# A change to a kernel

A Trainium2 kernel in raw Bass. Each change is traced through the code before it is run; then its result is given, and at the end why.

## The inputs

From the reference program:

~~~python
D_MODEL = 1024
BATCH = 1
SEQ = 512
DEPTH = 1
N_HEADS = 8
N_KV = 2
GQ = N_HEADS // N_KV
HD = 64
Q_WIDTH = N_HEADS * HD
KV_WIDTH = N_KV * HD
WINDOW = 128
BLK = 128
N_FGROUPS = 4
FG_DIM = 128
F_WIDTH = N_FGROUPS * FG_DIM
N_BUCKETS = 32
MAX_DIST = 128
D_FF = 2816
EPS = 1e-6
NEG = -1e30
IN_WIDTH = Q_WIDTH + 2 * KV_WIDTH + F_WIDTH + 2 * D_MODEL
kernel_name = "hybrid_window_gqa_fnet_gated_macaron"
_drawn_inputs = setup_inputs
def setup_inputs(seed: int = 0) -> dict:
    key = jax.random.key(seed)
    ks = jax.random.split(key, 20)
    f32 = jnp.float32
    def w(k, shape, fan_in):
        return jax.random.normal(k, shape, f32) * (fan_in ** -0.5)
    def gain(k, shape):
        return 1.0 + 0.02 * jax.random.normal(k, shape, f32)
    return {
        "x": jax.random.normal(ks[0], (BATCH, SEQ, D_MODEL), f32),
        "g_ffn1": gain(ks[1], (DEPTH, D_MODEL)),
        "w_up1": w(ks[2], (DEPTH, D_MODEL, 2 * D_FF), D_MODEL),
        "w_down1": w(ks[3], (DEPTH, D_FF, D_MODEL), D_FF),
        "g_mix": gain(ks[4], (DEPTH, D_MODEL)),
        "w_in": w(ks[5], (DEPTH, D_MODEL, IN_WIDTH), D_MODEL),
        "b_gate": 0.01 * jax.random.normal(ks[6], (DEPTH, 2 * D_MODEL), f32),
        "sink": 0.5 * jax.random.normal(ks[7], (DEPTH, N_HEADS), f32),
        "rel_bias": 0.5 * jax.random.normal(ks[8], (N_BUCKETS, N_HEADS), f32),
        "w_branch_a": w(ks[9], (DEPTH, Q_WIDTH, D_MODEL), Q_WIDTH),
        "w_branch_b": w(ks[10], (DEPTH, F_WIDTH, D_MODEL), F_WIDTH),
        "w_out": w(ks[11], (DEPTH, D_MODEL, D_MODEL), D_MODEL),
        "g_ffn2": gain(ks[12], (DEPTH, D_MODEL)),
        "w_up2": w(ks[13], (DEPTH, D_MODEL, 2 * D_FF), D_MODEL),
        "w_down2": w(ks[14], (DEPTH, D_FF, D_MODEL), D_FF),
        "g_final": gain(ks[15], (D_MODEL,)),
    }
def setup_inputs(seed=0):
    import zlib
    import numpy as np
    out = dict(_drawn_inputs(seed))
    spreads = {}
    factors = {'g_ffn1': 6.11,
     'g_mix': 7.208,
     'b_gate': 64.0,
     'sink': 8.0,
     'g_ffn2': 7.717,
     'g_final': 8.168}
    for name, (base, spread) in spreads.items():
        noise = np.random.default_rng([zlib.crc32(name.encode()), seed]).standard_normal(out[name].shape)
        drawn = base * np.exp(spread * noise) if base else spread * noise
        out[name] = __import__('jax').numpy.asarray(drawn.astype(out[name].dtype))
    for name, factor in factors.items():
        out[name] = (out[name] * factor).astype(out[name].dtype)
    return out
~~~

## The kernel

This version passes the check below. Parts that the changes do not touch are left out, as marked.

~~~python
from contextlib import ExitStack
import numpy as np
import concourse.bass as bass
from concourse import mybir
F32 = mybir.dt.float32
F32R = mybir.dt.float32r
ACT = mybir.ActivationFunctionType
ALU = mybir.AluOpType
P = 128
SEQ, D_MODEL, D_FF = 512, 1024, 2816
N_HEADS, N_KV, HD = 8, 2, 64
GQ = N_HEADS // N_KV
BLK = WINDOW = 128
N_BUCKETS, MAX_DIST = 32, 128
N_FGROUPS, FG_DIM = 4, 128
Q_WIDTH, KV_WIDTH, F_WIDTH = N_HEADS * HD, N_KV * HD, N_FGROUPS * FG_DIM
EPS, NEG = 1e-6, -1e30
DK = D_MODEL // P
FK = D_FF // P
TB = SEQ // P
SLOTS = 4
BANKS = 4
DOWN_TILES = [list(range(14, 20)), list(range(2, 8)), list(range(8, 14)), [0, 1, 20, 21]]
DOWN_PARTS = [len(tiles) for tiles in DOWN_TILES]
assert sorted(sum(DOWN_TILES, [])) == list(range(FK)) and len(DOWN_PARTS) == SLOTS
DIRECT = 4
VECTOR_SUMS = 2
PAIRS = FK - DIRECT
assert DIRECT % 2 == 0 and PAIRS % 2 == 0
UP_GRANULES = 2 * DIRECT + SLOTS * PAIRS
G_UP = [0, None]
G_DOWN = [UP_GRANULES, None]
G_F = G_DOWN[0] + SLOTS * DK
G_K = G_F + N_FGROUPS
G_V, G_Q = G_K + 1, G_K + 2
G_B = G_Q + GQ
G_A = G_B + 2 * DK
G_OUT = G_A + 2 * DK
G_UP[1] = G_OUT + DK
G_DOWN[1] = G_UP[1] + UP_GRANULES
G_WIN = [g + 2 * DIRECT for g in G_UP]
G_END = G_DOWN[1] + SLOTS * DK
O_UP = [0, None]
O_DOWN = [2 * DIRECT, None]
O_F = O_DOWN[0] + DK
O_K = O_F
O_V, O_Q = O_K + 1, O_K + 2
O_B = O_Q + GQ
O_A = O_B + 2 * DK
O_OUT = O_A + 2 * DK
# ... lines 51 to 53 left out
B_SUM, B_RSTD = [4, 0, 4, 4], [5, 1, 5]
B_F, B_POS, B_COS, B_SIN, B_VT = [4, 5, 6, 7], [4, 5], 6, 7, 3
B_S = 4
B_PT, B_O = [2, 6], 3
B_B = [0, 1, 7]
HALF = SEQ // 2
T_B11, T_2, T_B21, T_4, T_1, T_3, T_B22, T_B12 = range(8)
T_HI_ORDER = [T_B11, T_1, T_B21, T_2, T_4, T_3, T_B22]
T_LO_ORDER = [T_B11, T_2, T_B21, T_4, T_1, T_3, T_B22]
HK = DK // 2
G0, G1, G2, G3 = range(4)
W_X, W_Y = [4, 5], [6, 7]
CONV = [7, 8, 9, 1, 2, 3, 4, 5, 6, 0, 10]
NHALF = SEQ // 2
TP = TB // 2
CH_AT = 2 * TP * NHALF
TABLE = CH_AT + 2 * FG_DIM
C_ALL, S_ODD, S_EVEN = slice(P, P + NHALF + 2), slice(0, P), slice(P + NHALF + 1, 2 * NHALF)
FILL = 8
X_SCALAR = [("h", 0), ("w", 0), ("h", 1), ("c", 0), ("h", 2), ("h", 3), ("h", 4), ("h", 5), ("h", 6), ("h", 7),
            ("w", 1), ("s", 0), ("s", 1), ("s", 2), ("s", 3), ("w", 2), ("w", 3), ("w", 4), ("d", 0), ("w", 5)]
X_VECTOR = [("h", 0), ("w", 0), ("x", 0), ("h", 1), ("h", 2), ("h", 3), ("h", 4), ("h", 5), ("h", 6), ("h", 7),
            ("x", 6), ("w", 1), ("x", 1), ("x", 2), ("x", 3), ("x", 4), ("x", 5), ("x", 7), ("v", 0), ("w", 2),
            ("w", 3), ("w", 4), ("d", 0), ("w", 5)]
NREL = 2 * WINDOW + 1
ROWS = 4 * DK + 2 * DK
def t5_buckets():
    rel = np.arange(-WINDOW, WINDOW + 1)
    half = N_BUCKETS // 2
    max_exact = half // 2
    n = np.abs(rel)
    n_safe = np.maximum(n, 1).astype(np.float32)
    large = max_exact + (np.log(n_safe / max_exact) / np.log(MAX_DIST / max_exact)
                         * (half - max_exact)).astype(np.int32)
    large = np.minimum(large, half - 1)
    return (rel > 0).astype(np.int32) * half + np.where(n < max_exact, n, large)
# ... lines 90 to 103 left out
def window(nb):
    blocks = [TB - 1 - j for j in (nb + 1, nb, nb - 1) if 0 <= j < TB]
    return blocks, blocks[0] - (TB - 2 - nb)
MIXER_TENSOR = """
# ... lines 108 to 125 left out
MIXER_SCALAR = """
# ... lines 127 to 135 left out
MIXER_VECTOR = """
# ... lines 137 to 151 left out
def mixer_schedule(order):
    words = [step.split() for step in order.replace("\n", " ").split(";") if step.strip()]
    return [(kind, *map(int, numbers)) for kind, *numbers in words]
def granule_tiles(g):
    for down in G_DOWN:
        if down <= g < down + SLOTS * DK:
            return DOWN_PARTS[(g - down) % SLOTS]
    if G_B <= g < G_A and (g - G_B) % SLOTS >= 2 or G_A <= g < G_OUT and (g - G_A) % 2:
        return GQ
    return DK
def landed(g):
    return 16 * (g // SLOTS + 1 - PAIRS * sum(g >= down for down in G_DOWN))
def window_count(q, group):
    if group == G3:
        return SLOTS * (q + 1) - (q == PAIRS - 1)
    if group == G0:
        return SLOTS * q - 1 if q else 0
    return SLOTS * q + group
def turn_index(u, b):
    return sum(len(window(v // N_KV)[0]) for v in range(u)) + b
def build(nc, io):
# ... lines 173 to 179 left out
    bias_rows = nc.dram_tensor("bias_rows", [N_HEADS, SEQ], F32, kind="Internal").ap()
    with ExitStack() as ctx:
        base = 16512
        at = [base]
        TILE_AT = SEQ * 4
        def place(name, shape, dt, offset=None):
            here = at[0] if offset is None else offset
            size = int(np.prod(shape[1:])) * 4
            t = nc.alloc_sbuf_tensor_at(name, shape, dt, offset=here)
            if offset is None:
                at[0] = here + (size + 31) // 32 * 32
            return t, here, (size + 31) // 32 * 32
# ... lines 192 to 257 left out
        def reuse(name, shape, dt):
            t, where, size = place(name, shape, dt, here[0])
            here[0] += size
            assert here[0] <= act_end
            return t, where
# ... lines 263 to 283 left out
        banks = [ctx.enter_context(nc.psum_tensor(f"bank{i}", [P, SEQ], F32)) for i in range(8)]
        def sem(name):
            return ctx.enter_context(nc.semaphore(name))
# ... lines 287 to 296 left out
        w_hi_ready, h_hi_ready, sq_ready = sem("w_hi_ready"), sem("h_hi_ready"), sem("sq_ready")
# ... lines 298 to 317 left out
        mixed, m_lo_ready, scaled_dve = sem("mixed"), sem("m_lo_ready"), sem("scaled_dve")
        w_used, turned, bias_done = sem("w_used"), sem("turned"), sem("bias_done")
        gain_turned = sem("gain_turned")
        sum_done, rstd_done, v_turned = sem("sum_done"), sem("rstd_done"), sem("v_turned")
# ... lines 322 to 332 left out
        def tile(t, m):
            if isinstance(m, int):
                return t[:, m * SEQ:(m + 1) * SEQ]
            return t[:, bass.ds(m * SEQ, SEQ)]
        def h_of(n):
            return (h_hi, h_lo) if n == NORM_MIX else (hf_hi, hf_lo)
        def z_bank(r, p):
            return (O_DOWN[r] + p) % BANKS
        def pair_slot(r, group):
            return (G_WIN[r] + group) % SLOTS
        def halves(ap):
            return ap.rearrange("p (b t) -> p b t", b=2)
        def x_bank(m):
            return [2, 3, 4, 5, 6, 7, 1, 2][m]
        def uv_of(i):
            return uv_t[:, i, :] if i < 3 else ub_t[:, :]
        def group_of_four(t, slot, kk):
            return t[:, slot, N_FGROUPS * kk:N_FGROUPS * (kk + 1), :].rearrange("p f n -> p (f n)")
        def half_rows(v):
            return slice(v * HD, (v + 1) * HD)
        q_of = [qo_hi, qo_lo]
        def last_bank(h):
            return (O_DOWN[1] + DK - 1 + h) % BANKS
        def gain(n, m):
            if isinstance(m, int):
                return consts[:, n * DK + m:n * DK + m + 1]
            return consts[:, bass.ds(m + n * DK, 1)]
        @block.sync
        def _(sp):
            def load(g, dst, src, it=0, n=0):
                if g >= SLOTS or n:
                    sp.wait_ge(w_lo_ready, g - SLOTS + 1 + n * it)
                sp.dma_start(dst, src).then_inc(raw_landed[g % SLOTS], 16)
            def up(r, it, j, n=0):
                g = G_UP[r] + j
                col = it * (2 * P) + (j // 2) * P + (j % 2) * D_FF
                cols = slice(col, col + P) if isinstance(it, int) else bass.ds(sp.snap(col), P)
                load(g, raw[:, g % SLOTS, :, :], w_up[r][:, :, cols], it, n)
            def window_loads(r, q, it=0):
                if q == 1:
                    sp.wait_ge(w_lo_ready, G_WIN[r])
                elif q:
                    sp.wait_ge(w_lo_ready, G_WIN[r] + window_count(q - 2, G1) + 1 + 2 * SLOTS * it)
                for a, group, at_, row in ((0, G0, 0, 0), (0, G1, 0, HK), (1, G1, HK, HK), (1, G3, HK, 0)):
                    col = (DIRECT + q) * P + a * D_FF + 2 * P * it
                    cols = slice(col, col + P) if isinstance(it, int) else bass.ds(sp.snap(col), P)
                    sp.dma_start(pair_raw[q % 2][:, pair_slot(r, group), at_:at_ + HK, :],
                                 w_up[r][:, row:row + HK, cols]).then_inc(pair_landed[q % 2], 16)
            def down(r, m, j, n=0):
                g = G_DOWN[r] + j
                cols = slice(m * P, (m + 1) * P) if isinstance(m, int) else bass.ds(sp.snap(m * P), P)
                if j < SLOTS - 1:
                    k0, nk = DOWN_TILES[j][0], DOWN_PARTS[j]
                    load(g, raw[:, g % SLOTS, 0:nk, :], w_down[r][:, k0:k0 + nk, cols], m, n)
                else:
                    k0, k1 = DOWN_TILES[j][0], DOWN_TILES[j][2]
                    load(g, raw[:, g % SLOTS, 2:4, :], w_down[r][:, k1:k1 + 2, cols], m, n)
                    cols = slice(m * P, (m + 1) * P) if isinstance(m, int) else bass.ds(sp.snap(m * P), P)
                    sp.dma_start(raw[:, g % SLOTS, 0:2, :], w_down[r][:, k0:k0 + 2, cols]).then_inc(down_second, 16)
# ... lines 392 to 397 left out
            for r in range(2):
# ... lines 399 to 405 left out
                if r == 1:
                    sp.wait_ge(w_used, G_UP[1])
                window_loads(r, 0)
                window_loads(r, 1)
# ... lines 410 to 461 left out
        def _(act):
            def copy(dst, src, scale=1.0):
                return nc.scalar.activation(dst, src, ACT.Copy, scale=scale)
            def split_hi(g, it=0, n=0):
                s, static = g % SLOTS, isinstance(it, int)
                nk = granule_tiles(g + n * it if static else g)
                act.wait_ge(raw_landed[s], landed(g) + 4 * n * it)
                if static and G_Q <= g + n * it < G_Q + GQ:
                    act.wait_ge(q_second[g + n * it - G_Q], 16)
                full = g + n * it if static else g
                for r, at_down in enumerate(G_DOWN):
                    if at_down <= full < at_down + SLOTS * DK and g % SLOTS == SLOTS - 1:
                        turn_ = (full - at_down) // SLOTS + (0 if static else it * (n // SLOTS))
                        act.wait_ge(down_second, turn_ * 16 + (16 * (DK * r + 1)))
                at_a = g - G_A if not static or n == 0 else g + n * it - G_A
                if 0 <= at_a < 2 * DK and at_a % 2:
                    turn_ = at_a // SLOTS + (0 if static else it)
                    act.wait_ge(a_second[at_a % SLOTS // 2], 16 * turn_ + 16)
                if g >= SLOTS:
                    act.wait_ge(w_used, g - SLOTS + 1 + n * it)
                copy(w_hi[:, s, 0:nk, :], raw[:, s, 0:nk, :]).then_inc(w_hi_ready, 1)
            def square_free(n, m):
                if not isinstance(m, int) or m >= 3:
                    act.wait_ge(sum_added, m + ((DK - 1) * (n - 1) - 2))
            def residual(n, m, odd, first=False):
                if n < NORM_FINAL:
                    copy(tile(h_of(n)[0], m), tile(xT, m), scale=gain(n, m)).then_inc(h_hi_ready, 1)
                else:
                    copy(gate_t[odd][:, :], tile(xT, m), scale=gain(n, m)).then_inc(h_hi_ready, 1)
                square(tile(xT, m), odd, first)
            def square(src, odd, first):
                nc.scalar.activation(ssum[:, :] if first else sq[:, odd, :], src, ACT.Square).then_inc(sq_ready, 1)
# ... lines 494 to 504 left out
            def diagonal_hi(n):
                act.wait_ge(rinv_ready, n + 1)
                for t in range(TB):
                    last = copy(diag_hi[:, t * P:(t + 1) * P], ident[:, :], scale=rinv[:, t:t + 1])
                last.then_inc(diag_hi_ready, 1)
            def x_hi(m):
                act.wait_ge(turned, m + 1)
                copy(tile(hf_hi, m), banks[x_bank(m)][:, :], scale=gain(NORM_FFN1, m)).then_inc(h_hi_ready, 1)
            def constants():
                act.wait_ge(bias_done, 1)
                copy(consts[:, DK:ROWS], banks[1][:, 0:ROWS - DK]).then_inc(consts_ready, 1)
                act.wait_ge(fills_ready, 3)
                copy(bias_row[:, P - 1:P - 1 + NREL], banks[1][0:N_HEADS, ROWS:ROWS + NREL]).then_inc(row_ready, 1)
                act.wait_ge(consts_ready, 1)
            def x_square(t):
                if t == 0:
                    for c in range(4):
                        act.wait_ge(x_landed[c], 16)
                else:
                    act.wait_ge(rows_squared, t)
                nc.scalar.activation(sq[:, :, :].rearrange("p a b -> p (a b)"), x_rows[:, t, :], ACT.Square,
                                     accum_out=row_squares[:, t:t + 1]).then_inc(rows_squared, 1)
# ... lines 527 to 537 left out
            def direct_hi(r, j):
                split_hi(G_UP[r] + j)
            def silu(r, d):
                act.wait_ge(out_read, O_UP[r] + 2 * d + 1)
                nc.scalar.activation(gate_t[d % 2][:, :], gate_t[d % 2][:, :], ACT.Silu).then_inc(silu_ready, 1)
            def direct_pairs(r):
                if r == 1:
                    direct_hi(r, 4)
                    diagonal_hi(NORM_FFN2)
                    direct_hi(r, 5)
                silu(r, 0)
                direct_hi(r, 6)
                silu(r, 1)
                direct_hi(r, 7)
                t_rounded(r, T_B11)
                if r == 0:
                    act.wait_ge(row_ready, 1)
                    act.dma_start(bias_rows, bias_row[:, :]).then_inc(bias_stored, 16)
                t_rounded(r, T_1)
                t_rounded(r, T_B21)
                group_hi(r, 0, G0)
                t_rounded(r, T_2)
                silu(r, 2)
                group_hi(r, 0, G1)
                t_rounded(r, T_4)
                t_rounded(r, T_3)
                silu(r, 3)
                group_hi(r, 0, G2)
                t_rounded(r, T_B22)
            def t_rounded(r, t):
                act.wait_ge(normed, 2 * HK * r + (HK if t in (T_B11, T_1) else 2 * HK))
                if t in (T_1, T_2, T_4, T_3):
                    act.wait_ge(t_formed, 4 * r + 1 + [T_1, T_2, T_4, T_3].index(t))
                copy(t_hi[:, t, :, :], t_sum[:, t, :, :]).then_inc(t_hi_ready, 1)
            def group_hi(r, q, group, it=0):
                slot = pair_slot(r, group)
                nk = HK if group == G3 else DK
                if group == G0:
                    act.wait_ge(s2_ready, PAIRS * r + q + 1 + 2 * it)
                elif group == G1:
                    act.wait_ge(pair_landed[q % 2], 64 * (PAIRS // 2 * r + q // 2 + 1) + 64 * it)
                elif group == G2:
                    act.wait_ge(s13_ready, 2 * (PAIRS * r + q + 1) + 4 * it)
                else:
                    act.wait_ge(s4_ready, PAIRS * r + q + 1 + 2 * it)
                count = G_WIN[r] + window_count(q, group)
                act.wait_ge(w_used, count - SLOTS + 1 + (1 if q == 1 and group == G0 else 0) + 2 * SLOTS * it)
                copy(w_hi[:, slot, 0:nk, :], pair_raw[q % 2][:, slot, 0:nk, :]).then_inc(w_hi_ready, 1)
            def first_product(r, q, it=0):
                act.wait_ge(p1_done, PAIRS * r + q + 1 + 2 * it)
                if q >= 2:
                    act.wait_ge(u3_ready, PAIRS * r + q - 1 + 2 * it)
                copy(p1_t[:, q % 2, :], banks[W_X[q % 2]][:, 0:HALF]).then_inc(p1_ready, 1)
            def silu_c11(r, q, it=0):
                act.wait_ge(c11_done, PAIRS * r + q + 1 + 2 * it)
                if q == 0:
                    act.wait_ge(product_ready, DIRECT * (r + 1))
                if q >= 2:
                    act.wait_ge(win_ready, PAIRS * r + q - 1 + 2 * it)
                nc.scalar.activation(gate_t[q % 2][:, 0:HALF], banks[W_X[q % 2]][:, 0:HALF],
                                     ACT.Silu).then_inc(c11_read, 1)
            def silu_c12(r, q, it=0):
                act.wait_ge(c12_ready, PAIRS * r + q + 1 + 2 * it)
                nc.scalar.activation(gate_t[q % 2][:, HALF:SEQ], gate_t[q % 2][:, HALF:SEQ],
                                     ACT.Silu).then_inc(gates_ready, 1)
            def pair_frame(r, q, it=0):
                group_hi(r, q, G2, it) if q else None
                first_product(r, q, it)
                group_hi(r, q + 1, G0, it)
                if q:
                    silu_c12(r, q - 1, it)
                group_hi(r, q, G3, it)
                silu_c11(r, q, it)
                group_hi(r, q + 1, G1, it)
            def a_rounded(r, c):
                tiles = slice(2 * c * SEQ, (2 * c + 2) * SEQ)
                if c < 6:
                    act.wait_ge(w_used, G_WIN[r] + window_count(PAIRS - 1, [G0, G0, G1, G1, G2, G2][c]) + 1)
                elif c == 6:
                    act.wait_ge(w_used, G_DOWN[r] + 1)
                else:
                    act.wait_ge(w_lo_ready, G_WIN[r] + window_count(PAIRS - 2, G3) + 1)
                if 2 * c + 1 >= DIRECT:
                    act.wait_ge(win_ready, PAIRS * r + 2 * c + 2 - DIRECT)
                else:
                    act.wait_ge(product_ready, DIRECT * r + 2 * c + 2)
                copy(a_hi[:, tiles], a_t[:, tiles]).then_inc(a_hi_ready, 1)
            def last_pair(r):
                q, g = PAIRS - 1, G_DOWN[r]
                group_hi(r, q, G2)
                a_rounded(r, CONV[0])
                first_product(r, q)
                a_rounded(r, CONV[1])
                silu_c12(r, q - 1)
                group_hi(r, q, G3)
                split_hi(g)
                a_rounded(r, CONV[2])
                a_rounded(r, CONV[3])
                silu_c11(r, q)
                split_hi(g + 1)
                for i in (4, 5, 6):
                    a_rounded(r, CONV[i])
                split_hi(g + 2)
                for i in (7, 8, 9):
                    a_rounded(r, CONV[i])
                silu_c12(r, q)
                act.wait_ge(w_used, g + 1)
                split_hi(g + 3)
                a_rounded(r, CONV[10])
            def turned_rows(m, odd):
                act.wait_ge(y_turned, m + 1)
                dst = y_rows[:, :, m * P:(m + 1) * P] if isinstance(m, int) else y_rows[:, :, bass.ds(m * P, P)]
                copy(dst, banks[6 + odd][:, :].rearrange("p (t d) -> p t d", t=TB)).then_inc(y_rows_ready, 1)
            def ffn_down(r, it, first=False, last=False, n=2 * SLOTS):
                for j in range(2):
                    g, m = G_DOWN[r] + SLOTS * j, 2 * it + j
                    ahead = not (r == 1 and last and j == 1)
                    if ahead:
                        for i in range(3):
                            split_hi(g + SLOTS + i, it, n)
                    if r == 1 and not (first and j == 0):
                        turned_rows(m - 1, 1 - j)
                    if not ahead:
                        break
                    nrm = NORM_MIX if r == 0 else NORM_FINAL
                    square_free(nrm, m)
                    act.wait_ge(out_read, O_DOWN[r] + j + 1 + 2 * it)
                    residual(nrm, m, j, first and j == 0)
                    if ahead:
                        split_hi(g + SLOTS + 3, it, n)
            for r in range(2):
                direct_pairs(r)
                pair_frame(r, 0)
                with act.Fori(0, PAIRS // 2 - 1) as it:
                    pair_frame(r, 1, it)
                    pair_frame(r, 2, it)
                last_pair(r)
                if r == 0:
                    act.wait_ge(consts_ready, 1)
                ffn_down(r, 0, first=True)
                with act.Fori(1, DK // 2 - 1) as it:
# ... lines 679 to 778 left out
                def mix(pair, n=SLOTS):
                    for i in range(2):
                        m = 2 * pair + i
                        split_hi(G_A + 2 * i + SLOTS, pair, n)
                        act.wait_ge(out_read, O_A + 2 * i + 1 + n * pair)
                        b = 4 * DK
                        b_gate = consts[:, b + m:b + m + 1] if isinstance(m, int) else consts[:, bass.ds(m + b, 1)]
                        nc.scalar.activation(gate_t[i][:, :], gate_t[i][:, :], ACT.Sigmoid,
                                             bias=b_gate).then_inc(gate_ready, 1)
                        split_hi(G_A + 2 * i + 1 + SLOTS, pair, n)
                        act.wait_ge(mixed, m + 1)
                        copy(tile(m_hi, m), up_t[i][:, :]).then_inc(m_hi_ready, 1)
# ... lines 791 to 817 left out
        def _(dve):
            vec = nc.vector
            def split_lo(g, it=0, n=0):
                s = g % SLOTS
                nk = granule_tiles(g + n * it if isinstance(it, int) else g)
                dve.wait_ge(w_hi_ready, g + 1 + n * it)
                vec.tensor_tensor(w_lo[:, s, 0:nk, :], raw[:, s, 0:nk, :], w_hi[:, s, 0:nk, :].bitcast(F32),
                                  ALU.subtract).then_inc(w_lo_ready, 1)
            def lo(dst, full, hi):
                return vec.tensor_tensor(dst, full, hi.bitcast(F32), ALU.subtract)
            def new_h_lo(n, m):
                dve.wait_ge(h_hi_ready, m + (DK * n + 1))
                hi_t, lo_t = h_of(n)
                vec.scalar_tensor_tensor(out=tile(lo_t, m), in0=tile(xT, m), scalar=gain(n, m),
                                         in1=tile(hi_t, m).bitcast(F32), op0=ALU.mult,
                                         op1=ALU.subtract).then_inc(h_lo_ready, 1)
            def norm_factors(n):
                mean(n)
                diagonal(n)
                factors(n)
            def diagonal(n):
                dve.wait_ge(rinv_ready, n + 1)
                dve.wait_ge(diag_hi_ready, n + 1)
                for t in range(TB):
                    block = slice(t * P, (t + 1) * P)
                    last = vec.scalar_tensor_tensor(out=diag_lo[:, block], in0=ident[:, :], scalar=rinv[:, t:t + 1],
                                                    in1=diag_hi[:, block].bitcast(F32), op0=ALU.mult, op1=ALU.subtract)
                last.then_inc(diag_lo_ready, 1)
            def factors(n):
                dve.wait_ge(rstd_done, n + 1)
                vec.tensor_copy(rstd[:, :], banks[B_RSTD[n]][:, :]).then_inc(rstd_ready, 1)
                dve.wait_ge(rstd_ready, n + 1)
            def mean(n, blocks=(0, TB), nth=0):
                t0, t1 = blocks
                dve.wait_ge(sum_done, n + nth)
                vec.tensor_scalar(var[:, t0:t1], banks[B_SUM[n]][:, 2 * t0:2 * t1:2], 1.0 / D_MODEL, EPS, ALU.mult,
                                  ALU.add).then_inc(var_ready, 1)
# ... lines 855 to 874 left out
            def direct_lo(r, j):
                split_lo(G_UP[r] + j)
            def gate(r, d):
                dve.wait_ge(w_used, G_UP[r] + 2 * d + 1)
                vec.tensor_tensor(gate_t[d % 2][:, :], banks[(O_UP[r] + 2 * d) % BANKS][:, :], rstd[:, :],
                                  ALU.mult).then_inc(out_read, 1)
            def up(r, d):
                dve.wait_ge(w_used, G_UP[r] + 2 * d + 2)
                vec.tensor_tensor(up_t[d % 2][:, :], banks[(O_UP[r] + 2 * d + 1) % BANKS][:, :], rstd[:, :],
                                  ALU.mult).then_inc(out_read, 1)
            def swish(r, d):
                dve.wait_ge(out_read, O_UP[r] + 2 * d + 2)
                dve.wait_ge(silu_ready, DIRECT * r + d + 1)
                vec.tensor_tensor(tile(a_t, d), gate_t[d % 2][:, :], up_t[d % 2][:, :],
                                  ALU.mult).then_inc(product_ready, 1)
            def direct_pairs(r):
# ... lines 891 to 920 left out
                t_rest(r, T_B21)
                group_lo(r, 0, G0)
                gate(r, 3)
                t_rest(r, T_4)
                group_lo(r, 0, G1)
                t_rest(r, T_1)
                sums(r, 1)
                up(r, 3)
                group_lo(r, 0, G2)
                t_rest(r, T_3)
                u2(r, 0)
                group_lo(r, 1, G0)
                t_rest(r, T_B22)
                swish(r, 3)
            def normed_h(n, m):
                left, right = (T_B11, T_B12) if m < HK else (T_B21, T_B22)
                dst = t_sum[:, left:right + 1:right - left, m % HK, :]
                vec.scalar_tensor_tensor(out=dst, in0=halves(tile(xT, m)), scalar=gain(n, m), in1=halves(rstd[:, :]),
                                         op0=ALU.mult, op1=ALU.mult).then_inc(normed, 1)
            def t_difference(r, i):
                to, one, two = ((T_1, T_B12, T_B11), (T_2, T_B22, T_1), (T_4, T_B21, T_2), (T_3, T_B22, T_B12))[i]
                dve.wait_ge(normed, 2 * HK * r + (HK if to == T_1 else 2 * HK))
                if i in (1, 2):
                    dve.wait_ge(t_formed, 4 * r + i)
                vec.tensor_tensor(t_sum[:, to, :, :], t_sum[:, one, :, :], t_sum[:, two, :, :],
                                  ALU.subtract).then_inc(t_formed, 1)
            def t_rest(r, t):
                users = {T_B11: 1, T_1: 2, T_2: 3, T_B21: 3, T_4: 3, T_3: 4, T_B22: 4}
                dve.wait_ge(t_formed, 4 * r + users[t])
                dve.wait_ge(t_hi_ready, len(T_HI_ORDER) * r + T_HI_ORDER.index(t) + 1)
                lo(t_lo[:, t, :, :], t_sum[:, t, :, :], t_hi[:, t, :, :]).then_inc(t_lo_ready, 1)
            def sums(r, q, it=0):
                blk = pair_raw[q % 2]
                a11, a22 = blk[:, pair_slot(r, G0), 0:HK, :], blk[:, pair_slot(r, G1), HK:DK, :]
                a21, s13 = blk[:, pair_slot(r, G3), HK:DK, :], blk[:, pair_slot(r, G2), :, :]
                dve.wait_ge(pair_landed[q % 2], 64 * (PAIRS // 2 * r + q // 2 + 1) + 64 * it)
                vec.tensor_tensor(s13[:, HK:DK, :], a11, a21, ALU.subtract).then_inc(s13_ready, 1)
                vec.tensor_tensor(s13[:, 0:HK, :], a21, a22, ALU.add).then_inc(s13_ready, 1)
                if isinstance(it, int) and q < VECTOR_SUMS:
                    a12, s2 = blk[:, pair_slot(r, G1), 0:HK, :], blk[:, pair_slot(r, G0), HK:DK, :]
                    dve.wait_ge(s13_ready, 2 * (PAIRS * r + q) + 1)
                    vec.tensor_tensor(s2, a22, s13[:, HK:DK, :], ALU.subtract).then_inc(s2_ready, 1)
                    dve.wait_ge(s2_ready, PAIRS * r + q + 1)
                    vec.tensor_tensor(blk[:, pair_slot(r, G3), 0:HK, :], a12, s2, ALU.subtract).then_inc(s4_ready, 1)
            def group_lo(r, q, group, it=0):
                slot = pair_slot(r, group)
                nk = HK if group == G3 else DK
                if group == G1:
                    dve.wait_ge(s4_ready, PAIRS * r + q + 1 + 2 * it)
                dve.wait_ge(w_hi_ready, G_WIN[r] + window_count(q, group) + 1 + 2 * SLOTS * it)
                vec.tensor_tensor(w_lo[:, slot, 0:nk, :], pair_raw[q % 2][:, slot, 0:nk, :],
                                  w_hi[:, slot, 0:nk, :].bitcast(F32), ALU.subtract).then_inc(w_lo_ready, 1)
            def u2(r, q, it=0):
                dve.wait_ge(p1_ready, PAIRS * r + q + 1 + 2 * it)
                dve.wait_ge(w_used, G_WIN[r] + window_count(q, G0) + 1 + 2 * SLOTS * it)
                vec.tensor_tensor(u2_t[:, q % 2, :], banks[W_Y[q % 2]][:, 0:HALF], p1_t[:, q % 2, :],
                                  ALU.add).then_inc(u2_ready, 1)
            def c2(r, q, it=0):
                dve.wait_ge(w_used, G_WIN[r] + window_count(q, G2) + 1 + 2 * SLOTS * it)
                vec.tensor_tensor(u3_t[:, :], banks[W_Y[q % 2]][:, 0:HALF], p1_t[:, q % 2, :],
                                  ALU.add).then_inc(u3_ready, 1)
                dve.wait_ge(u3_ready, PAIRS * r + q + 1 + 2 * it)
                vec.tensor_tensor(halves(up_t[q % 2][:, :]), halves(banks[z_bank(r, q % 2)][:, :]),
                                  u3_t[:, :].unsqueeze(1).broadcast_to([P, 2, HALF]), ALU.add).then_inc(z_read, 1)
            def c12(r, q, it=0):
                dve.wait_ge(u2_ready, PAIRS * r + q + 1 + 2 * it)
                dve.wait_ge(w_used, G_WIN[r] + window_count(q, G3) + 1 + (q == PAIRS - 1) + 2 * SLOTS * it)
                vec.tensor_tensor(gate_t[q % 2][:, HALF:SEQ], banks[z_bank(r, q % 2)][:, HALF:SEQ], u2_t[:, q % 2, :],
                                  ALU.add).then_inc(c12_ready, 1)
            def swiglu(r, q, it=0):
                dve.wait_ge(z_read, PAIRS * r + q + 1 + 2 * it)
                dve.wait_ge(gates_ready, PAIRS * r + q + 1 + 2 * it)
                dve.wait_ge(c11_read, PAIRS * r + q + 1 + 2 * it)
                vec.tensor_tensor(tile(a_t, DIRECT + q + 2 * it), gate_t[q % 2][:, :], up_t[q % 2][:, :],
                                  ALU.mult).then_inc(win_ready, 1)
            def pair_frame(r, q, it=0):
                if q:
                    c2(r, q - 1, it)
                    sums(r, q + 1, it)
                    group_lo(r, q, G2, it)
                if q:
                    u2(r, q, it)
                    c12(r, q - 1, it)
                    group_lo(r, q + 1, G0, it)
                group_lo(r, q, G3, it)
                if q:
                    swiglu(r, q - 1, it)
                group_lo(r, q + 1, G1, it)
            def a_rest(r, i):
                tiles = slice(2 * CONV[i] * SEQ, (2 * CONV[i] + 2) * SEQ)
                dve.wait_ge(a_hi_ready, len(CONV) * r + i + 1)
                lo(a_lo[:, tiles], a_t[:, tiles], a_hi[:, tiles]).then_inc(a_lo_ready, 1)
            def last_pair(r):
                q, g = PAIRS - 1, G_DOWN[r]
                c2(r, q - 1)
                group_lo(r, q, G2)
                a_rest(r, 0)
                u2(r, q)
                a_rest(r, 1)
                c12(r, q - 1)
                group_lo(r, q, G3)
                swiglu(r, q - 1)
                split_lo(g)
                a_rest(r, 2)
                c2(r, q)
                a_rest(r, 3)
                split_lo(g + 1)
                for i in (4, 5, 6):
                    a_rest(r, i)
                split_lo(g + 2)
                a_rest(r, 7)
                a_rest(r, 8)
                c12(r, q)
                a_rest(r, 9)
                swiglu(r, q)
                split_lo(g + 3)
                a_rest(r, 10)
            def residual(n, m, o, scale, it=0, per=0):
                vec.scalar_tensor_tensor(out=tile(xT, m), in0=banks[o % BANKS][:, :], scalar=scale, in1=tile(xT, m),
                                         op0=ALU.mult, op1=ALU.add).then_inc(out_read, 1)
            def ffn_down(r, it, last=False, n=2 * SLOTS):
                nrm = NORM_MIX if r == 0 else NORM_FINAL
                for j in range(2):
                    g, o, m = G_DOWN[r] + SLOTS * j, O_DOWN[r] + j, 2 * it + j
                    ahead = not (r == 1 and last and j == 1)
                    if not ahead:
                        break
                    for i in range(3):
                        split_lo(g + SLOTS + i, it, n)
                    dve.wait_ge(w_used, g + SLOTS + n * it)
                    residual(nrm, m, o, 0.5)
                    if nrm < NORM_FINAL:
                        dve.wait_ge(out_read, o + 1 + 2 * it)
                        new_h_lo(nrm, m)
                    split_lo(g + SLOTS + 3, it, n)
            for r in range(2):
                direct_pairs(r)
                pair_frame(r, 0)
                with dve.Fori(0, PAIRS // 2 - 1) as it:
                    pair_frame(r, 1, it)
                    pair_frame(r, 2, it)
                last_pair(r)
                with dve.Fori(0, DK // 2 - 1) as it:
                    ffn_down(r, it)
                ffn_down(r, DK // 2 - 1, last=True)
                if r == 1:
                    break
                for step in mixer_schedule(MIXER_VECTOR):
                    kind = step[0]
                    if kind == "f":
                        grp = step[1]
                        if grp == N_FGROUPS - 1:
                            for t in range(TP):
                                if t == 0:
                                    dve.wait_ge(f_done, 3)
                                else:
                                    dve.wait_ge(w_used, G_F + N_FGROUPS)
                                dve.wait_ge(f_copied, t + 1)
                                for i, op in ((t, ALU.subtract), (TP + t, ALU.add)):
                                    vec.scalar_tensor_tensor(out=uv_of(i), in0=banks[B_F[TP + t]][:, :],
                                                             scalar=rinv[:, TP + t:TP + t + 1], in1=gate_t[t][:, :],
                                                             op0=ALU.mult, op1=op).then_inc(uv_formed, 1)
                            for nth, i in enumerate((0, 2, 1, 3)):
# ... lines 1084 to 1091 left out
                    elif kind == "k":
                        dve.wait_ge(w_used, G_K + 1)
                        vec.tensor_tensor(ga_t[:, ::-1], banks[O_K % BANKS][:, :], rstd[:, :], ALU.mult).then_inc(out_read, 1)
                    elif kind == "k_rest":
# ... lines 1096 to 1100 left out
                    elif kind == "v":
                        dve.wait_ge(w_used, G_V + 1)
                        vec.tensor_tensor(ua_t[:, ::-1], banks[O_V % BANKS][:, :], rstd[:, :], ALU.mult).then_inc(out_read, 1)
                    elif kind == "split":
                        split_lo(G_K + SLOTS + step[1])
                    elif kind == "q_read":
                        c = step[1]
                        dve.wait_ge(w_used, G_Q + c + 1)
                        vec.scalar_tensor_tensor(out=gate_t[(c + 1) % 2][:, :], in0=banks[(O_Q + c) % BANKS][:, :],
                                                 scalar=HD ** -0.5, in1=rstd[:, :], op0=ALU.mult,
# ... lines 1111 to 1193 left out
                    elif kind == "gate_b":
                        pair, i = step[1:]
                        n = SLOTS * pair + i
                        dve.wait_ge(w_used, G_B + n + 1)
                        if pair:
                            dve.wait_ge(out_read, O_B + n - 1)
                        vec.tensor_tensor(gate_t[i][:, :], banks[B_B[n % 3]][:, :], rstd[:, :], ALU.mult).then_inc(out_read, 1)
                    elif kind == "take_b":
                        pair, i = step[1:]
                        dve.wait_ge(w_used, G_B + SLOTS * pair + 2 + i + 1)
                        dve.wait_ge(gate_ready, 2 * pair + i + 1)
                        bank = banks[B_B[(SLOTS * pair + 2 + i) % 3]]
                        vec.tensor_tensor(tile(mix_b, 2 * pair + i), bank[:, :], gate_t[i][:, :],
                                          ALU.mult).then_inc(out_read, 1)
                def mix(pair, n=SLOTS):
                    for i in range(2):
                        m, g, o = 2 * pair + i, G_A + 2 * i, O_A + 2 * i
                        split_lo(g + SLOTS, pair, n)
                        dve.wait_ge(out_read, o - 1 + n * pair)
                        dve.wait_ge(w_used, g + 1 + n * pair)
                        vec.tensor_tensor(gate_t[i][:, :], banks[o % BANKS][:, :], rstd[:, :], ALU.mult).then_inc(out_read, 1)
                        dve.wait_ge(gate_ready, m + (DK + 1))
                        dve.wait_ge(w_used, g + 2 + n * pair)
                        vec.tensor_tensor(up_t[i][:, :], banks[(o + 1) % BANKS][:, :], gate_t[i][:, :],
                                          ALU.mult).then_inc(out_read, 1)
# ... lines 1219 to 1226 left out
                for m in range(DK):
                    dve.wait_ge(w_used, G_OUT + m + 1)
                    residual(NORM_FFN2, m, O_OUT + m, 1.0)
                    dve.wait_ge(out_read, O_OUT + m + 1)
# ... lines 1231 to 1248 left out
        def _(pool):
# ... lines 1250 to 1257 left out
            for n in range(4):
# ... lines 1259 to 1268 left out
                if n in (NORM_FFN1, NORM_FFN2):
                    r = 0 if n == NORM_FFN1 else 1
                    for q in range(VECTOR_SUMS, PAIRS):
                        blk = pair_raw[q % 2]
                        a12, a22 = blk[:, pair_slot(r, G1), 0:HK, :], blk[:, pair_slot(r, G1), HK:DK, :]
                        s2, s3 = blk[:, pair_slot(r, G0), HK:DK, :], blk[:, pair_slot(r, G2), HK:DK, :]
                        pool.wait_ge(s13_ready, 2 * (PAIRS * r + q) + 1)
                        nc.gpsimd.tensor_tensor(s2, a22, s3, ALU.subtract).then_inc(s2_ready, 1)
                        pool.wait_ge(s2_ready, PAIRS * r + q + 1)
                        nc.gpsimd.tensor_tensor(blk[:, pair_slot(r, G3), 0:HK, :], a12, s2,
                                                ALU.subtract).then_inc(s4_ready, 1)
        @block.tensor
        def _(pe):
            def passes(out_ap, pairs, lo_ready=None, first=True, last=True):
                for i, (w, x_) in enumerate(pairs):
                    nc.tensor.matmul(out_ap, w[0], x_[0], start=first and i == 0, stop=False)
                    nc.tensor.matmul(out_ap, w[0], x_[1], start=False, stop=False)
                if lo_ready is not None:
                    pe.wait_ge(*lo_ready)
                for i, (w, x_) in enumerate(pairs):
                    mm = nc.tensor.matmul(out_ap, w[1], x_[0], start=False, stop=last and i == len(pairs) - 1)
                return mm
            def granule(g, out_ap, x_parts, first=True, last=True, it=0, n=0, tiles=None, x_ready_at=None, done=True,
# ... lines 1292 to 1313 left out
                if done:
                    mm.then_inc(w_used, 1)
                return mm
            def h_parts(k):
                return tile(h_hi, k), tile(h_lo, k)
            def hf_parts(k):
                return tile(hf_hi, k), tile(hf_lo, k)
            def h_ready(n):
                def wait(k):
                    pe.wait_ge(h_hi_ready, DK * n + k + 1)
                    pe.wait_ge(h_lo_ready, DK * n + k + 1)
                return wait
            def sum_squares(n):
                pe.wait_ge(sum_added, (DK - 1) * n)
                for t in range(TB):
                    mm = nc.tensor.matmul(banks[B_SUM[n]][:, 2 * t:2 * t + 2], ssum[:, t * P:(t + 1) * P], ones_r[:, 0:2].bitcast(F32),
                                          start=True, stop=True)
                mm.then_inc(sum_done, 1)
            def spread_factors(n):
                pe.wait_ge(diag_hi_ready, n + 1)
                nc.tensor.matmul(banks[B_RSTD[n]][:, :], ones_r[:, :], diag_hi[:, :], start=True, stop=False)
                pe.wait_ge(diag_lo_ready, n + 1)
                nc.tensor.matmul(banks[B_RSTD[n]][:, :], ones_r[:, :], diag_lo[:, :], start=False, stop=True).then_inc(rstd_done, 1)
            def x_tile(m):
                if m % 2 == 0:
                    pe.wait_ge(x_landed[m // 2], 16)
                if m == DK - 2:
                    pe.wait_ge(row_ready, 1)
                if m == DK - 1:
                    pe.wait_ge(x_ready, 1)
                for t in range(TB):
                    mm = nc.tensor.transpose(banks[x_bank(m)][:, t * P:(t + 1) * P],
                                             x_rows[:, t, m * P:(m + 1) * P], ident[:, :])
                mm.then_inc(turned, 1)
            def warm_up(count):
                for _ in range(count):
                    nc.tensor.matmul(banks[1][:, SEQ - P:SEQ], ones_r[:, :].bitcast(F32), ones_r[:, :].bitcast(F32), start=True, stop=True)
            pe.wait_ge(fills_ready, 1)
# ... lines 1352 to 1355 left out
            def ffn_first(tiles):
                last = tiles[-1] == DK - 1
                granule(G_UP[0], banks[O_UP[0] % BANKS][:, :], hf_parts, first=tiles[0] == 0, last=last, tiles=tiles,
                        done=last, by_tile=True, x_ready_at=h_ready(NORM_FFN1))
            def ffn_up(r, it, first=False, n=SLOTS):
                nrm = NORM_FFN1 if r == 0 else NORM_FFN2
                for j in range(SLOTS):
# ... lines 1363 to 1375 left out
                    if first and r == 1 and j == 1:
                        spread_factors(nrm)
            def product(r, q, it, group, at_, t, out_ap, first=True):
                slot, hi, lo_ = pair_slot(r, group), t_hi[:, t, :, :], t_lo[:, t, :, :]
                ready = G_WIN[r] + window_count(q, group) + 1 + 2 * SLOTS * it
                pe.wait_ge(w_hi_ready, ready)
                if q <= 1 and isinstance(it, int):
# ... lines 1383 to 1393 left out
            def last_product(r, q, it=0):
                pe.wait_ge(z_read, PAIRS * r + q + 1 + 2 * it)
                product(r, q, it, G3, 0, T_B22, banks[z_bank(r, q % 2)][:, HALF:SEQ], first=False).then_inc(w_used, 1)
            def pair_frame(r, q, it=0):
                p = q % 2
                x_ap, y_ap, z = banks[W_X[p]][:, 0:HALF], banks[W_Y[p]][:, 0:HALF], banks[z_bank(r, p)]
                if q >= 2:
                    pe.wait_ge(c11_read, PAIRS * r + q - 1 + 2 * it)
                product(r, q, it, G0, 0, T_B11, x_ap).then_inc(p1_done, 1)
                if q >= 2:
                    pe.wait_ge(u3_ready, PAIRS * r + q - 1 + 2 * it)
                product(r, q, it, G0, HK, T_2, y_ap).then_inc(w_used, 1)
                if q:
                    last_product(r, q - 1, it)
                pe.wait_ge(p1_ready, PAIRS * r + q + 1 + 2 * it)
                product(r, q, it, G1, 0, T_B21, x_ap, first=False).then_inc(c11_done, 1)
                if q >= 2:
                    pe.wait_ge(c12_ready, PAIRS * r + q - 1 + 2 * it)
                elif q == 0:
                    pe.wait_ge(out_read, O_DOWN[r] - 2)
                product(r, q, it, G1, HK, T_4, z[:, 0:HALF]).then_inc(w_used, 1)
                product(r, q, it, G2, 0, T_1, z[:, HALF:SEQ])
                pe.wait_ge(u2_ready, PAIRS * r + q + 1 + 2 * it)
                product(r, q, it, G2, HK, T_3, y_ap, first=False).then_inc(w_used, 1)
            def a_parts(tiles):
                return lambda k: (tile(a_hi, tiles[k]), tile(a_lo, tiles[k]))
            def turn_rows(m, odd):
                pe.wait_ge(h_hi_ready, m + (DK * NORM_FINAL + 1))
                if not isinstance(m, int) or m >= 2:
                    pe.wait_ge(y_rows_ready, m - 1)
                for t in range(TB):
                    mm = nc.tensor.transpose(banks[6 + odd][:, t * P:(t + 1) * P],
                                             gate_t[odd][:, t * P:(t + 1) * P], ident[:, :])
                mm.then_inc(y_turned, 1)
# ... lines 1428 to 1439 left out
                        def a_ready(k, tiles=DOWN_TILES[j]):
                            if k % 2 == 0:
                                need = len(CONV) * r + 1 + CONV.index(tiles[k] // 2)
                                pe.wait_ge(a_hi_ready, need)
                                pe.wait_ge(a_lo_ready, need)
# ... lines 1445 to 1462 left out
            for r in range(2):
# ... lines 1464 to 1477 left out
                def f_rows(j):
                    g = G_F + j
                    slot = g % SLOTS
                    def rows_of(t, k, i):
                        return t[:, k * SEQ + i * P:k * SEQ + (i + 1) * P]
# ... lines 1483 to 1491 left out
                    for t in range(TB):
# ... lines 1493 to 1495 left out
                        if j == N_FGROUPS - 1 and t < TB - 1:
                            mm.then_inc(f_done, 1)
                    mm.then_inc(w_used, 1)
                for step in mixer_schedule(MIXER_TENSOR):
                    kind = step[0]
# ... lines 1501 to 1529 left out
                        def of_sines(t):
                            return t.rearrange("p (b n) -> p b n", n=P)[:, 0:TB:TB - 1, :]
                        def of_cosines(t):
                            return t[:, C_ALL]
# ... lines 1534 to 1629 left out
                def mixed_ready(k):
                    if k == 0 or k == DK - 1:
                        need = DK - 1 if k == 0 else DK
                        pe.wait_ge(m_hi_ready, need)
                        pe.wait_ge(m_lo_ready, need)
# ... lines 1635 to 1660 left out
                    def parts(k, tiles=DOWN_TILES[j]):
                        cols = slice(tiles[k] * SEQ + h * HALF, tiles[k] * SEQ + (h + 1) * HALF)
                        return a_hi[:, cols], a_lo[:, cols]
# ... lines 1664 to 1672 left out
INPUTS = ["x", "g_ffn1", "w_up1", "w_down1", "g_mix", "w_in", "b_gate", "sink", "rel_bias", "w_branch_a",
          "w_branch_b", "w_out", "g_ffn2", "w_up2", "w_down2", "g_final"]
def kernel(**inputs):
# ... lines 1676 to 1681 left out
    for name, a in host.items():
        arrays[f"in_{name}_dram"] = a
        io[name] = nc.dram_tensor(f"in_{name}_dram", a.shape, mybir.dt.from_np(a.dtype), kind="ExternalInput").ap()
    io["out"] = nc.dram_tensor("out_dram", (1, SEQ, D_MODEL), F32, kind="ExternalOutput").ap()
# ... lines 1686 to 1689 left out
~~~

## The check

Each version is built for the chip and then run in the instruction-level simulator with its race detector on. The run must end, and the outputs must be finite and agree with the reference within bounds. A version can fail by a data race, a semaphore race, a deadlock, NaN or inf, wrong values, a read of memory that it has not written, or a refusal by the build. The simulator fills memory that was never written with NaN and refuses most reads of bytes that still belong to an earlier tile. The race detector takes semaphore waits and drains, with what follows from them, as order. Queue order serves between TensorE's matmuls and transposes, except in the row-tile case below; on another engine it does not order a compute instruction's write after an earlier compute instruction's read, whatever the distance. It also counts as data races, when nothing orders them, two engines on one PSUM bank and 32-partition quadrant, reads included; two matmuls from different row tiles of one tiling mode into one bank and quadrant; and two Pool instructions in which different Q7 cores both read or both write the same 16 partitions, the cores being counted from each operand's start partition. A wait on an engine's compute instruction covers its earlier compute instructions. Most reads of SBUF or PSUM bytes last written under another tensor's name are refused, padding included.

## Change 1, to the kernel above

~~~diff
--- before.py
+++ after.py
@@ -628,8 +628,8 @@
                 a_rounded(r, CONV[0])
                 first_product(r, q)
                 a_rounded(r, CONV[1])
+                group_hi(r, q, G3)
                 silu_c12(r, q - 1)
-                group_hi(r, q, G3)
                 split_hi(g)
                 a_rounded(r, CONV[2])
                 a_rounded(r, CONV[3])
@@ -996,16 +996,15 @@
             def pair_frame(r, q, it=0):
                 if q:
                     c2(r, q - 1, it)
+                    group_lo(r, q, G1, it)
                     sums(r, q + 1, it)
                     group_lo(r, q, G2, it)
-                if q:
                     u2(r, q, it)
                     c12(r, q - 1, it)
                     group_lo(r, q + 1, G0, it)
                 group_lo(r, q, G3, it)
                 if q:
                     swiglu(r, q - 1, it)
-                group_lo(r, q + 1, G1, it)
             def a_rest(r, i):
                 tiles = slice(2 * CONV[i] * SEQ, (2 * CONV[i] + 2) * SEQ)
                 dve.wait_ge(a_hi_ready, len(CONV) * r + i + 1)
@@ -1013,6 +1012,7 @@
             def last_pair(r):
                 q, g = PAIRS - 1, G_DOWN[r]
                 c2(r, q - 1)
+                group_lo(r, q, G1)
                 group_lo(r, q, G2)
                 a_rest(r, 0)
                 u2(r, q)
@@ -1029,12 +1029,12 @@
                     a_rest(r, i)
                 split_lo(g + 2)
                 a_rest(r, 7)
+                c12(r, q)
                 a_rest(r, 8)
-                c12(r, q)
+                swiglu(r, q)
                 a_rest(r, 9)
-                swiglu(r, q)
+                a_rest(r, 10)
                 split_lo(g + 3)
-                a_rest(r, 10)
             def residual(n, m, o, scale, it=0, per=0):
                 vec.scalar_tensor_tensor(out=tile(xT, m), in0=banks[o % BANKS][:, :], scalar=scale, in1=tile(xT, m),
                                          op0=ALU.mult, op1=ALU.add).then_inc(out_read, 1)
~~~

### Trace

1. Hunks in order.
   - ACT `last_pair`: `group_hi(r, q, G3)` now precedes `silu_c12(r, q - 1)`. Touches the `w_hi` G3 slot, `w_hi_ready`, `gates_ready`.
   - DVE `pair_frame`: `group_lo` for G1 goes from the end of frame q-1 to just after `c2` in frame q. Touches the `w_lo` G1 slot, `w_lo_ready`.
   - DVE `last_pair`, start: gains `group_lo(r, q, G1)`.
   - DVE `last_pair`, end: `c12(r, q)` and `swiglu(r, q)` each move one `a_rest` earlier, and `a_rest(r, 10)` precedes `split_lo(g + 3)`.

2. Constants: PAIRS = 18, so q = 0..17. `window_count`: G0(q) = 4q-1 (0 at q=0), G1 = 4q+1, G2 = 4q+2, G3 = 4q+4, except G3(17) = 71. PE increments `w_used` in the order G0(q), last_product(q-1), G1(q), G2(q). Near the end that is G0(17) = 67, last_product(16) = 68, G1(17) = 69, G2(17) = 70.

3. First hunk: does the moved `group_hi` still wait for the old readers of its slot? `pair_slot` ignores q, so G3(16) and G3(17) share one `w_hi` slot.
   - The wait is `act.wait_ge(w_used, count - SLOTS + 1 ...)`, with count = G_WIN + 71, so it asks for G_WIN + 68. That covers indices 0..67, ending at G0(17).
   - In a middle trip, q = 5, count is 24 and the wait is 21, which covers index 20 = last_product(4). There the slot's last reader is covered.
   - At q = 17 the `- (q == PAIRS - 1)` makes it one short: last_product(16), index 68, is not covered.

4. What ordered it before? `silu_c12(r, 16)` waits `c12_ready` for 17, meaning DVE's `c12(16)`. That one waits `w_used` at G_WIN + 68 + 1 = 69, so last_product(16) was complete. This wait now comes after the copy.

5. Do other ACT waits in front of the copy supply it?
   - `group_hi(r, 17, G2)`: `w_used` 70-4+1 = 67, and `s13_ready`, raised by `sums(17)`. Too early.
   - `first_product(r, 17)`: `p1_done` 18 is raised by G0(17)'s first half, which PE issues before `last_product(r, q - 1, it)`. Its `u3_ready` wait is for c2(15).
   - `a_rounded` of CONV[0] = 7 and CONV[1] = 8: the else branch waits `w_lo_ready` for G3(16), index 68, which says the low part was written, not that PE read it. `win_ready` is 12 and 14, far earlier pairs.
   - `s4_ready` 18 comes from Pool after `sums(17)`, in DVE frame 16.

   None follows last_product(16). PE starts it only after `z_read` 17 from `c2(16)`, then reads the slot, while ACT may already be writing rows 0:HK through `copy(w_hi[:, slot, 0:nk, :], ...)`. The inner lines of `product` are partly left out, but it takes the slot, waits on its `w_hi_ready`, and its increment marks the slot's use. The architecture page of the Trainium skill says engines run in parallel and synchronise only through semaphores, so PE's read and ACT's write are unordered.

6. DVE frame hunk: does the order of `w_lo_ready` change? G3(0), G1(1), G2(1), G0(2), G3(1), G1(2) is unchanged, and `last_pair` supplies G1(17), so no count is lost. Does frame q block? `group_lo(q, G1)` needs ACT's `group_hi(q, G1)` from frame q-1, which rests on c11_done(q-1), earlier than the w_used that `c2(q-1)` already awaited. `sums(q+1)` needs loads gated on G1(q-1) in `w_lo_ready`, produced in DVE frame q-1. No cycle.

7. Did the moved `group_lo` protect `up_t` in `c2(q-1)`? Its last reader is swiglu(q-3). Inside c2, `dve.wait_ge(u3_ready, ...)` waits on a DVE instruction later than that read, which closes it. For `u3_t`, swiglu(q-2)'s `z_read` wait covers the preceding reader.

8. Tail: `c12(17)` waits `w_used` 71+1+1 = 73, the first down granule included. Its tiles 14..19 are a_rest 0..2, already issued, and `split_lo(g)` too; PE's own order there is left out. `a_rest(10)` needs ACT's CONV[10], which needs win_ready 18, now raised earlier by `swiglu(17)`. No printed line makes it depend on `split_lo(g + 3)`.

9. Weighing: one fault stands, ACT's write of the G3 slot of `w_hi` for q = 17 against PE's read in last_product(16), unordered on every schedule. No deadlock shows ahead of it. The forecast is a data race reported in the first feed-forward's `last_pair`, r = 0.

Verdict before the run: it fails with a data race (chance of passing: 4 in 100).

### Result

The version failed with a data race.

~~~text
RaceCondition: Single-core race (core 0)
WRITE(w_hi_70) without proper synchronization with prior op READ(w_hi_70) which is PE instruction #1685, but this WRITE is only synchronized with PE instructions through #1683.
Prior Instruction I-4280 :  PE Matmult out=[dt.float32@bank0_set+256:[[512, 128], [1, 256]]] in=[dt.float32r@t_lo_68_set+6144:[[7168, 128], [1, 256]], dt.float32r@w_hi_70_set+3072:[[4096, 128], [1, 128]]] start_tensor_calc=False stop_tensor_calc=False tile_size=(128, 128) tile_position=(0, 0) 
Current Instruction I-808 : ACT Activation wait:S[w_used]>=76 out=[dt.float32r@w_hi_70_set+3072:[[4096, 128], [1, 512]]] in=[dt.float32@raw_69_set+3072:[[4096, 128], [1, 512]], 0, 1, 0] func=ActivationFunctionType.Copy  update:S[w_hi_ready]++1
~~~

## Trying a fix

Steps 3 to 5 found this: `w_used` >= 76 is G_WIN + 68 with G_WIN = 8. The read at w_hi_70_set+3072 is last_product(16) in bank0, whose increment makes 77. The copy must wait for 77, so the moved order can stay.

~~~diff
--- before.py
+++ after.py
@@ -582,5 +582,6 @@
                     act.wait_ge(s4_ready, PAIRS * r + q + 1 + 2 * it)
                 count = G_WIN[r] + window_count(q, group)
-                act.wait_ge(w_used, count - SLOTS + 1 + (1 if q == 1 and group == G0 else 0) + 2 * SLOTS * it)
+                late = (q, group) in ((1, G0), (PAIRS - 1, G3))
+                act.wait_ge(w_used, count - SLOTS + 1 + (1 if late else 0) + 2 * SLOTS * it)
                 copy(w_hi[:, slot, 0:nk, :], pair_raw[q % 2][:, slot, 0:nk, :]).then_inc(w_hi_ready, 1)
             def first_product(r, q, it=0):
~~~

The copy for G3 of pair 17 now waits for 77, the count that `c12(16)` already awaits, in both feed-forwards. PE reaches it with G0(17) split and `z_read` 17 from `c2(16)`, neither needing the later `silu_c12(16)`, so no cycle appears. No increment moves. The remaining risk is a second fault in the moved G1 low part or in the tail, where the order of PE is left out; the printed waits look sufficient. Chance of passing: 88 in 100.

The patched version passed the check.

The pass confirms that one more count orders this copy; the patched version was not run on a chip. The patch cures the fault and keeps the swap. An `act.wait_ge` in `last_pair` before the copy would serve too. "now waits for 77 ... in both feed-forwards" holds for r = 0 alone; for r = 1 the count is G_WIN[1] + 69. The other hunks were not tested alone.

## Why change 1 failed

A copy that refills a slot whose last reader is on another engine must be ordered after that reader, by its own wait or by one in front of it. In the passing kernel `silu_c12(r, q - 1)` stood in front of the copy and brought that order through `c12_ready` and the `w_used` wait of `c12`. The Trainium skill's architecture page says that engines run in parallel and synchronise only through semaphores, so on a chip ACT could overwrite weights PE has yet to read (not run).

The trace in hindsight. The forecast was right, and for the right cause. Step 3 decided it with the short count at q = 17; steps 4 and 5 then showed what had supplied the order and that nothing else did.

One false step: step 6 says of G1(q-1) "produced in DVE frame q-1". At q = 1 that is G1(0), which `direct_pairs` issues through `group_lo(r, 0, G1)`; the finding is unaffected.

Step 5 leaned on the partly left-out `product`; the message settles that doubt by showing its matmul reading `w_hi`. The tail in step 8 rested on left-out PE order; the pass of the patched version shows no fault there in the simulator.

To carry over. When a slot-refilling copy is moved ahead of another instruction on its engine, check the copy's own wait and those still in front of it against the last reader of that slot, especially at the last trip where a count has a special case. The instruction passed over may have carried the missing order.
